# A change to a kernel

A Trainium2 kernel in Tile. Each change is traced through the code before it is run; then its result is given, and at the end why.

## The inputs

From the reference program:

~~~python
D_MODEL = 1024
BATCH = 1
SEQ = 1024
DEPTH = 2
CHUNK = 64
N_A_LAYERS = DEPTH // 2
N_B_LAYERS = DEPTH - N_A_LAYERS
GMLP_BLOCK = 128
GMLP_WIDTH = D_MODEL
GMLP_GROUPS = 8
GMLP_GROUP_DIM = GMLP_WIDTH // GMLP_GROUPS
N_HEADS = 16
HEAD_DIM = D_MODEL // N_HEADS
LEFT_CHUNKS = 8
BAND = (LEFT_CHUNKS + 1) * CHUNK
PAD = LEFT_CHUNKS * CHUNK
REL_CLIP = 128
REL_SIZE = 2 * REL_CLIP + 1
D_FF = ((8 * D_MODEL // 3 + 127) // 128) * 128
CONV_WIDTH = 3
EPS = 1e-6
NEG_INF = -1e30
kernel_name = "hybrid_gmlp_chunkattn_yoco_convffn"
_drawn_inputs = setup_inputs
def setup_inputs(seed: int = 0) -> dict:
    key = jax.random.key(seed)
    ks = jax.random.split(key, 20)
    nrm = lambda k, shape, s: jax.random.normal(k, shape, jnp.float32) * s
    gain = lambda k, shape: 1.0 + nrm(k, shape, 0.02)
    HD = N_HEADS * HEAD_DIM
    return {
        "x": nrm(ks[0], (BATCH, SEQ, D_MODEL), 1.0),
        "a_norm_g": gain(ks[1], (N_A_LAYERS, D_MODEL)),
        "a_w_in": nrm(ks[2], (N_A_LAYERS, D_MODEL, 2 * GMLP_WIDTH), D_MODEL ** -0.5),
        "a_v_norm_g": gain(ks[3], (N_A_LAYERS, GMLP_WIDTH)),
        "a_w_s": nrm(ks[4], (N_A_LAYERS, GMLP_GROUPS, GMLP_BLOCK, GMLP_BLOCK), GMLP_BLOCK ** -0.5),
        "a_b_s": 1.0 + nrm(ks[5], (N_A_LAYERS, GMLP_GROUPS, GMLP_BLOCK), 0.01),
        "a_w_out": nrm(ks[6], (N_A_LAYERS, GMLP_WIDTH, D_MODEL), GMLP_WIDTH ** -0.5),
        "kv_norm_g": gain(ks[7], (D_MODEL,)),
        "w_kv": nrm(ks[8], (D_MODEL, 2 * HD), D_MODEL ** -0.5),
        "b_norm_g": gain(ks[9], (N_B_LAYERS, D_MODEL)),
        "b_w_q": nrm(ks[10], (N_B_LAYERS, D_MODEL, HD), D_MODEL ** -0.5),
        "b_rel_bias": nrm(ks[11], (N_B_LAYERS, N_HEADS, REL_SIZE), 0.5),
        "b_w_o": nrm(ks[12], (N_B_LAYERS, HD, D_MODEL), HD ** -0.5),
        "f_norm_g": gain(ks[13], (DEPTH, D_MODEL)),
        "f_w_in": nrm(ks[14], (DEPTH, D_MODEL, 2 * D_FF), D_MODEL ** -0.5),
        "f_conv_w": nrm(ks[15], (DEPTH, CONV_WIDTH, 2 * D_FF), CONV_WIDTH ** -0.5),
        "f_conv_b": nrm(ks[16], (DEPTH, 2 * D_FF), 0.01),
        "f_w_down": nrm(ks[17], (DEPTH, D_FF, D_MODEL), D_FF ** -0.5),
        "final_norm_g": gain(ks[18], (D_MODEL,)),
    }
def setup_inputs(seed=0):
    import zlib
    import numpy as np
    out = dict(_drawn_inputs(seed))
    spreads = {}
    factors = {'a_norm_g': 2.825,
     'a_v_norm_g': 6.2,
     'a_b_s': 8.0,
     'kv_norm_g': 8.0,
     'b_norm_g': 8.0,
     'f_norm_g': 3.267,
     'f_conv_b': 6.822,
     'final_norm_g': 8.412,
     'b_rel_bias': 3.492}
    for name, (base, spread) in spreads.items():
        noise = np.random.default_rng([zlib.crc32(name.encode()), seed]).standard_normal(out[name].shape)
        drawn = base * np.exp(spread * noise) if base else spread * noise
        out[name] = __import__('jax').numpy.asarray(drawn.astype(out[name].dtype))
    for name, factor in factors.items():
        out[name] = (out[name] * factor).astype(out[name].dtype)
    return out
~~~

## The kernel

This version passes the check below. Parts that the changes do not touch are left out, as marked.

~~~python
from contextlib import ExitStack
import numpy as np
import concourse.bass as bass
import concourse.tile as tile
from concourse import mybir
from concourse._compat import with_exitstack
F32 = mybir.dt.float32
F32R = mybir.dt.float32r
AF = mybir.ActivationFunctionType
ALU = mybir.AluOpType
AX = mybir.AxisListType
PSUM = bass.MemoryType.PSUM
DRAM = bass.MemoryType.DRAM
P = 128
# ... lines 15 to 27 stand in the diff
C_CW = 48
C_CB = C_CW + 2 * 3 * 2 * NF
C_B256 = C_CB + 2 * 2 * NF
C_N = C_B256 + NH
def f32(ap):
    return ap.bitcast(F32)
@with_exitstack
def trunk(ctx: ExitStack, tc: tile.TileContext, x, a_win, a_wst, a_bs, a_wout, w_kv, w_q, w_o,
          f_win, f_wdown, bias, cst, consts, fgain, out):
    nc = tc.nc
    V, S, G = nc.vector, nc.scalar, nc.gpsimd
    ctx.enter_context(tc.manual_schedule(engines={mybir.EngineType.PE}))
    clock, pending, inside = [0.0], [], [False]
    def tick(n=H):
        clock[0] += max(n / 2400, 0.107) + 0.0025
        if inside[0]:
            return
        inside[0] = True
        while pending and pending[0][0] <= clock[0]:
            pending.pop(0)[2]()
        inside[0] = False
    def put_off(us, fn):
        pending.append((clock[0] + us, len(pending), fn))
        pending.sort(key=lambda e: e[0])
    def catch_up():
        while pending:
            pending.pop(0)[2]()
# ... lines 55 to 61 stand in the diff
        psum["ctx"] = ExitStack()
        psum["a"] = psum["ctx"].enter_context(tc.tile_pool(name="pj", bufs=bufs, space=PSUM, reuse_waits="tile"))
        psum["s"] = psum["ctx"].enter_context(tc.tile_pool(name="sm", bufs=4, space=PSUM, reuse_waits="tile"))
        psum["n"] = n
    def close_psum():
        psum["ctx"].close()
    def psA(name):
        return psum["a"].tile([P, psum["n"]], F32, tag="pj", name=name)
    def psS(name):
        return psum["s"].tile([P, H], F32, tag="sm", name=name)
# ... lines 72 to 80 left out
    G.memset(mhalf, -0.5)
    def col(c):
        return cc[:, c:c + 1]
    def split(hi, lo, src, eng=V):
        S.copy(hi, src)
        eng.tensor_tensor(lo, src, f32(hi), op=ALU.subtract)
    def mm3(ps, terms):
        n = len(terms)
        for i, (wh, wl, xh, xl) in enumerate(terms):
            nc.tensor.matmul(ps, wh, xh, start=i == 0, stop=False)
            tick(ps.shape[1])
            nc.tensor.matmul(ps, wl, xh, start=False, stop=False)
            tick(ps.shape[1])
# ... lines 94 to 100 stand in the diff
            G.tensor_tensor(raw, raw, cc[:, gain:gain + KD].unsqueeze(2).broadcast_to([P, KD, P]), op=ALU.mult)
        hi = pool.tile([P, KD, P], F32R, tag="whi", name="whi")
        lo = pool.tile([P, KD, P], F32R, tag="wlo", name="wlo")
        split(hi, lo, raw)
        return hi, lo
    def proj(ps, w, xs):
        for _ in products(ps, w, xs, range(KD), KD - 1):
            pass
    def products(ps, w, xs, ks, last):
        wh, wl = w
        n = ps.shape[1]
        for k in ks:
            while xs[k] is None:
                pending.pop(0)[2]()
            nc.tensor.matmul(ps, wh[:, k, :], xs[k][0], start=k == 0, stop=False)
            tick(n)
            yield
            nc.tensor.matmul(ps, wl[:, k, :], xs[k][0], start=False, stop=False)
            tick(n)
            yield
        for k in ks:
            nc.tensor.matmul(ps, wh[:, k, :], xs[k][1], start=False, stop=k == last)
            tick(n)
            yield
    class Halves:
        def __init__(self, tiles):
            self.tiles = [t.rearrange("p (k c) -> p k c", c=P) for t in tiles]
        def __getitem__(self, i):
            return self.tiles[i[1] // 4][i[0], i[1] % 4, i[2]]
    def load_w_y(src):
        raw = wr.tile([P, KD, P], F32, tag="raw", name="raw")
        nc.sync.dma_start(raw, src)
        ys = [new_y() for _ in range(2)]
        for i in range(2):
            split(*ys[i], raw.rearrange("p k c -> p (k c)")[:, halves[i]])
        return tuple(Halves(t) for t in zip(*ys))
    def rstd_of(ms, n, pool):
        v = pool.tile([P, NB], F32, tag="st", name="st")
        r = pool.tile([P, NB], F32, tag="st", name="st")
        V.tensor_scalar(v[:, :n], ms, EPS, None, op0=ALU.add)
        G.tensor_tensor(r[:, :n], v[:, :n], mhalf[:, :n], op=ALU.pow)
        return r
    def spread(r, pool):
        dg = pool.tile([P, 4, P], F32, tag="f", name="dg")
        V.tensor_tensor(dg, ident.unsqueeze(1).broadcast_to([P, 4, P]),
                        r[:, 0:4].unsqueeze(2).broadcast_to([P, 4, P]), op=ALU.mult)
        bc = psS("bc")
# ... lines 148 to 154 stand in the diff
            S.activation(a, h, AF.Square)
        else:
            sq = pool.tile([P, H], F32, tag="f", name="sq")[:, 0:h.shape[1]]
            S.activation(sq, h, AF.Square)
            (V if m % 2 else G).tensor_tensor(a, a, sq, op=ALU.add)
    def rstd_rows(acc, pool, n=4):
        pm = psS("pm")
        for i in range(n):
            for j in range(2):
                nc.tensor.matmul(pm[:, i:i + 1], acc[j][:, i * P:(i + 1) * P], mean1, start=j == 0, stop=j == 1)
        return rstd_of(pm[:, 0:n], n, pool)
    def new_y():
        return yp.tile([P, H], F32R, tag="yh", name="yh"), yp.tile([P, H], F32R, tag="yl", name="yl")
    def norm_tile(h, bc, k, gain, pool):
        y = pool.tile([P, H], F32, tag="f", name="y")
        if gain is None:
            V.tensor_tensor(y, h, bc, op=ALU.mult)
        else:
            V.scalar_tensor_tensor(y, h, col(gain + k), bc, op0=ALU.mult, op1=ALU.mult)
        yh, yl = new_y()
        split(yh, yl, y, V if k % 2 else G)
        return yh, yl
# ... lines 177 to 200 stand in the diff
        wsh = a1.tile([P, KD, P], F32R, name="wsh")
        wsl = a1.tile([P, KD, P], F32R, name="wsl")
        bsb = a1.tile([P, KD, P], F32, name="bsb")
        def load_x(t):
            hs = halves[t]
            st = a2.tile([P, 4], F32, tag="xst", name="xst")
            st2 = a2.tile([P, 4, 2], F32, tag="xst2", name="xst2")
            xs = []
            for i in range(4):
                x2 = []
                for j in range(2):
                    x2.append(a8.tile([P, H], F32, tag="x", name="xt"))
                xs.append(x2)
# ... lines 214 to 221 left out
            def part(k):
                hk = h[k][:, hs]
                yh, yl = ys[t][k] = new_y()
# ... lines 225 to 235 left out
        def first_rstd(r):
            rb = a2.tile([P, H], F32, tag="rb", name="rb")
            S.copy(rb, spread(r, npl))
            return rb
        def gate(ys, rb, w):
# ... lines 241 to 256 left out
            for g in range(KD):
# ... lines 258 to 266 left out
                put_off(2.2, lambda g=g, vT=vT: value(g, vT))
            gs = [None] * KD
            def spatial(g, u):
                vn = npl.tile([P, H], F32, tag="f", name="vn")
                V.tensor_tensor(vn.rearrange("p (n c) -> p n c", c=P), vs[g].rearrange("p (n c) -> p n c", c=P),
                                vr[0][:, 0:4].unsqueeze(2).broadcast_to([P, 4, P]), op=ALU.mult)
                vh = a2.tile([P, H], F32R, tag="vh", name="vh")
                vl = a2.tile([P, H], F32R, tag="vl", name="vl")
                split(vh, vl, vn)
                put_off(1.5 + 1.5 * (g == 0), lambda: mix(g, u, vh, vl))
            def mix(g, u, vh, vl):
                sp = psS("sp")
# ... lines 279 to 285 stand in the diff
                V.tensor_tensor(s, s, u, op=ALU.mult)
                gh = yp.tile([P, H], F32R, tag="yh", name="gh")
                gl = yp.tile([P, H], F32R, tag="yl", name="gl")
                split(gh, gl, s)
                gs[g] = (gh, gl)
            for g in range(KD):
                w = load_w(a_win[g])
                ps = psA("ups")
                proj(ps, w, ys)
                u = a2.tile([P, H], F32, tag="u", name="u")
                V.tensor_tensor(u, ps, rb[0], op=ALU.mult)
                S.activation(u, u, AF.Gelu_apprx_tanh)
                put_off(5.0 if g == 0 else 0, lambda g=g, u=u: spatial(g, u))
# ... lines 299 to 309 stand in the diff
        ys = [[None] * KD, [None] * KD]
        load, transpose, part, stats = load_x(0)
        rb0, rb1 = [], []
        with tc.manual_schedule(engines={mybir.EngineType.Activation, mybir.EngineType.DVE}):
            load(0)
            for k in range(4):
                transpose(k, psA("xT"))
            for k in range(4):
                part(k)
            w = load_w(a_win[KD])
# ... lines 320 to 326 left out
        def load_ws():
            wsf = wr.tile([P, KD, P], F32, tag="raw", name="wsf")
# ... lines 329 to 331 left out
            split(wsh, wsl, wsf)
        put_off(15, load_ws)
        gs = gate(ys[0], rb0, w)
        load, transpose, part, stats = load_x(1)
        load(0)
        load(1)
        catch_up()
        r1 = stats()
        for k in range(KD):
            put_off(2.0 * k, lambda k=k: (transpose(k, psS("xT")), part(k)))
        put_off(16, lambda: rb1.append(first_rstd(r1)))
        acc = out_a(0, gs)
# ... lines 344 to 453 stand in the diff
    h_ctx.close()
    LAST = KD - 1
    os_ = [[None] * KD, [None] * KD]
    rows = [(slice(0, 64), slice(64, P)), (slice(64, P), slice(0, 64))]
    def psO(name):
        return psum["a"].tile([P, H], F32, tag="po", name=name)
    def psP(name):
        return psum["a"].tile([P, H], F32, tag="pr", name=name)
    def load_o(k, t):
# ... lines 463 to 468 stand in the diff
        QE, QS, KM, KS = ([b1.tile([P, T], F32R, name=f"{n}{c}") for c in range(2)] for n in ("qe", "qs", "km", "ks"))
        VH, VL = ([b1.tile([P, NB, P], F32R, name=f"{n}{c}") for c in range(2)] for n in ("vh", "vl"))
        for c in range(2):
            own, oth = rows[c]
            for tl, off, tag in ((QE[c], P, "o"), (KM[c], P + T, "den")):
                for hs in halves:
                    e = b2.tile([P, H], F32, tag=tag, name="e")
                    nc.sync.dma_start(e[oth], consts[oth, off + hs.start:off + hs.stop])
                    S.copy(tl[oth, hs], e[oth])
            G.memset(f32(VH[c][:, :, oth]), 1.0)
            G.memset(f32(VL[c][:, :, oth]), 0.0)
        parts = {}
        def operand(p, what, w, t):
            hs = halves[t]
            if t == 0:
                if what == "v":
                    parts[p, what] = [b1.tile([P, NB, 64], F32R, tag=f"v{n}", name=f"v{n}") for n in ("hi", "lo")]
# ... lines 486 to 495 stand in the diff
            if what == "q":
                S.mul(hi[:, hs], ps, 0.125)
                V.scalar_tensor_tensor(lo[:, hs], ps, 0.125, f32(hi[:, hs]), op0=ALU.mult, op1=ALU.subtract)
            elif what == "k":
                S.copy(hi[:, hs], ps)
                V.tensor_tensor(lo[:, hs], ps, f32(hi[:, hs]), op=ALU.subtract)
            else:
                vT = b2.tile([P, H], F32, tag="vT", name="vT")
                S.copy(vT, ps)
                put_off(1.2, lambda: transpose_v(vT, t, hi, lo))
        def heads():
            order = [(p, what) for p in range(1, KD) for what in ("q", "k", "v")]
            w = weights(*order[0])
            for n, (p, what) in enumerate(order):
                nw = weights(*order[n + 1]) if n + 1 < len(order) else None
# ... lines 511 to 513 left out
        def transpose_v(vT, t, hi, lo):
# ... lines 515 to 519 left out
            for c, vh, vl in ((0, VH[0][:, ns, 0:64], VL[0][:, ns, 0:64]), (1, hi[:, ns, :], lo[:, ns, :])):
                src = ptv[:, :, rows[c][0]]
# ... lines 522 to 534 left out
        class Max:
            def __init__(self, hd):
                self.hd, self.c = hd, hd % 2
                self.bt = b2.tile([P, 512], F32, tag="bias", name="bias")
                nc.sync.dma_start(self.bt, bias[hd])
                self.ma = b2.tile([P, NB], F32, tag="ma", name="ma")
                self.mb = b2.tile([P, NB], F32, tag="mb", name="mb")
            def block(self, b):
                c, bt, ma, mb = self.c, self.bt, self.ma, self.mb
                q = QE[c][:, b * P:(b + 1) * P]
                n2 = 1 if b == 0 else 2
                k0 = max(b - 4, 0)
                ps = psS("mx")[:, 0:n2 * P]
                nc.tensor.matmul(ps, q, KM[c][:, (b + 1 - n2) * P:(b + 1) * P], start=True, stop=True)
                tick(ps.shape[1])
                junk = b1.tile([P, 2 * P], F32, tag="junk", name="junk")
                V.tensor_tensor_reduce(junk[:, :n2 * P], ps, bt[:, 512 - n2 * P:512], 1.0, -3e38, op0=ALU.add, op1=ALU.max,
                                       accum_out=mb[:, b:b + 1])
                if b >= 2:
                    ps = psS("mx")[:, 0:(b - 1 - k0) * P]
                    nc.tensor.matmul(ps, q, KM[c][:, k0 * P:(b - 1) * P], start=True, stop=True)
                    tick(ps.shape[1])
                    V.reduce_max(ma[:, b:b + 1], ps, axis=AX.X)
                if b == NB - 1:
                    V.scalar_tensor_tensor(mb[:, 2:], ma[:, 2:], col(C_B256 + self.hd), mb[:, 2:], op0=ALU.add, op1=ALU.max)
# ... lines 560 to 566 left out
        class Head:
            def __init__(self, hd, bt, done):
                self.hd, self.c, self.bt, self.done = hd, hd % 2, bt, done
                self.po = [None, None]
                self.p = {}
# ... lines 572 to 601 left out
            def value(self, kb):
# ... lines 603 to 605 left out
                for t, (a, b) in enumerate(((q0, min(lo_end, H)), (max(q0, H), lo_end))):
# ... lines 607 to 612 left out
                    last = kb == (NB - 1 if t else 3)
# ... lines 614 to 621 left out
        class Pair:
            def __init__(self, p):
                self.p = p
                self.o, self.den = [None, None], [None, None]
            def done(self, c, t, po):
# ... lines 627 to 635 left out
                V.reciprocal(den, den)
                V.tensor_tensor(o, o, den, op=ALU.mult)
                if p == LAST:
                    oh = yp.tile([P, H], F32R, tag="yh", name="oh")
                    ol = yp.tile([P, H], F32R, tag="yl", name="ol")
                    split(oh, ol, o)
                    os_[t][p] = (oh, ol)
                    return
                oh = b1.tile([P, H], F32R, tag="oh", name="oh")
                ol = b1.tile([P, H], F32R, tag="ol", name="ol")
# ... lines 646 to 661 stand in the diff
            put_off(4.0 + 0.6 * b, lambda b=b: mx.block(b))
        put_off(10.5, mx.row)
        fill = heads()
        while pending:
            next(fill)
        def output(todo):
            for m, w, bank in todo:
                ps = bank("wo")
                yield from products(ps, w, os_[0], range(LAST), None)
                outs.append((m, w, ps))
        outs, head, waiting = [], None, []
        blocks = {2: (0, 1), 3: (2, 3), 4: (4, 5), 5: (6,), 6: (7,)}
        for s in range(NH * NB):
# ... lines 675 to 696 left out
            waiting.append((head, i))
# ... lines 698 to 703 left out
            if hd + 1 < NH:
                if i == 1:
                    mx = Max(hd + 1)
                for b in blocks.get(i, ()):
                    mx.block(b)
            if len(waiting) > LAG:
                h0, b = waiting.pop(0)
                h0.value(b)
            for _ in range(n - n // 2):
                next(fill, None)
            if i == NB - 1 and mx:
                mx.row()
        for h0, b in waiting:
            h0.value(b)
        for _ in fill:
            pass
# ... lines 720 to 760 stand in the diff
                for j in range(2):
                    put_off(0.6 * (2 * i + j), lambda i=i, j=j: rows(r, i, j))
        def rows(r, i, j):
            ts = slice(c0 + i * P, c0 + (i + 1) * P)
# ... lines 765 to 775 stand in the diff
    return w.reshape(KD, P, -1, P).transpose(2, 1, 0, 3)
def _cols(v):
    return v.reshape(-1, P).T
def _constants():
    c = np.zeros((P, P + 2 * T), np.float32)
    c[:, :P] = np.eye(P, dtype=np.float32)
# ... lines 782 to 818 left out
def kernel(**inputs):
# ... lines 820 to 823 left out
    for name, a in arrays_of(inputs).items():
        a = np.ascontiguousarray(a)
        arrays[f"in_{name}"] = a
        args.append(nc.dram_tensor(f"in_{name}", a.shape, mybir.dt.from_np(a.dtype), kind="ExternalInput").ap())
    args.append(nc.dram_tensor("out_0", (T, D), F32, kind="ExternalOutput").ap())
# ... lines 829 to 832 left out
~~~

## The check

Each version is built for the chip and then run in the instruction-level simulator with its race detector on. The run must end, and the outputs must be finite and agree with the reference within bounds. A version can fail by a data race, a semaphore race, a deadlock, NaN or inf, wrong values, a read of memory that it has not written, or a refusal by the build. The simulator fills memory that was never written with NaN and refuses most reads of bytes that still belong to an earlier tile. Tile gives a tile its slot at its first write; tiles of one tag take their slots in the order in which the code first writes them, while other ready work may be reordered; a deadlock over slots is found when the kernel is built.

## Change 1, to the kernel above

~~~diff
--- before.py
+++ after.py
@@ -15,13 +15,13 @@
 T = 1024
 D = 1024
 H = 512
+Q = 256
 KD = D // P
 NB = T // P
 FF = 2816
 NF = FF // P
 NH = 16
 LAG = 2
-GROUP = 2
 EPS = 1e-6
 NEG = -1e30
 C_AG, C_VG, C_KVG, C_BG, C_FG = 0, 8, 16, 24, 32
@@ -55,7 +55,6 @@
     cp = ctx.enter_context(tc.tile_pool(name="cp", bufs=1))
     yp = ctx.enter_context(tc.tile_pool(name="yp", bufs=16))
     wr = ctx.enter_context(tc.tile_pool(name="wr", bufs=3))
-    wp = ctx.enter_context(tc.tile_pool(name="wp", bufs=2))
     dp = ctx.enter_context(tc.tile_pool(name="dp", bufs=1, space=DRAM))
     psum = {}
     def open_psum(n, bufs):
@@ -94,7 +93,9 @@
         for i, (wh, wl, xh, xl) in enumerate(terms):
             nc.tensor.matmul(ps, wh, xl, start=False, stop=i == n - 1)
             tick(ps.shape[1])
-    def load_w(src, gain=None, pool=wp):
+    wps = []
+    def load_w(src, gain=None, pool=None):
+        pool = pool or wps[-1]
         raw = wr.tile([P, KD, P], F32, tag="raw", name="raw")
         nc.sync.dma_start(raw, src)
         if gain is not None:
@@ -148,7 +149,7 @@
         nc.tensor.matmul(bc, ones, dg.rearrange("p a b -> p (a b)"), start=True, stop=True)
         return bc
     def new_acc(pool):
-        return [pool.tile([P, H], F32, tag="acc", name="acc", bufs=4) for _ in range(2)]
+        return [pool.tile([P, H], F32, tag="acc", name="acc", bufs=2) for _ in range(2)]
     def square_sum(acc, h, m, pool):
         a = acc[m % 2][:, 0:h.shape[1]]
         if m < 2:
@@ -177,24 +178,105 @@
     def new_h(pool):
         return [pool.tile([P, T], F32, name=f"h{k}") for k in range(KD)]
     halves = [slice(0, H), slice(H, T)]
-    def norm(h, acc, t, gain, ys):
+    def norm(h, r, t, ys):
+        bc = spread(r, npl)
+        def tile_k(k):
+            ys[t][k] = norm_tile(h[k][:, halves[t]], bc, k, None, npl)
+        for k in range(KD):
+            put_off(0.9 * k, lambda k=k: tile_k(k))
+    L, R = slice(0, Q), slice(Q, H)
+    class Right:
+        def __init__(self, h, t, gain, temp):
+            self.h, self.hs, self.gain, self.temp = h, halves[t], gain, temp
+            self.d, self.b, self.t = {}, {}, {}
+        def scale(self, r):
+            self.bc = npl.tile([P, H], F32, tag="bc", name="bc", bufs=1)
+            S.copy(self.bc, spread(r, npl))
+        def put(self, k, src, names, eng):
+            y = new_y()
+            split(*y, src, eng)
+            for n, c in zip(names, (L, R)):
+                self.d[n, k] = tuple(a[:, c] for a in y)
+        def first(self, k):
+            y = [self.temp(i) for i in range(2)]
+            for i in range(2):
+                V.scalar_tensor_tensor(y[i], self.h[k + 4 * i][:, self.hs], col(self.gain + k + 4 * i), self.bc,
+                                       op0=ALU.mult, op1=ALU.mult)
+            tb, t3 = self.temp(2), self.temp(3)
+            V.tensor_tensor(tb[:, L], y[0][:, R], y[0][:, L], op=ALU.subtract)
+            V.tensor_tensor(tb[:, R], y[1][:, R], tb[:, L], op=ALU.subtract)
+            G.tensor_tensor(t3[:, L], y[1][:, R], y[0][:, R], op=ALU.subtract)
+            G.tensor_tensor(t3[:, R], y[1][:, L], tb[:, R], op=ALU.subtract)
+            if k % 2 == 0:
+                self.b[k // 2] = new_y()
+            b = tuple(a[:, R if k % 2 else L] for a in self.b[k // 2])
+            split(*b, y[0][:, L])
+            self.d["B11", k] = b
+            self.put(k, tb, ("T1", "T2"), V)
+            self.t[k] = y[1], t3
+        def second(self, k):
+            y1, t3 = self.t.pop(k)
+            self.put(k, y1, ("B21", "B22"), V)
+            self.put(k, t3, ("T3", "T4"), G if k % 2 else V)
+        def get(self, name, k):
+            while (name, k) not in self.d:
+                pending.pop(0)[2]()
+            return self.d[name, k]
+    def left(src, pool):
+        raw = []
+        for a in src:
+            raw.append(wr.tile([P, KD, P], F32, tag="raw", name="raw"))
+            nc.sync.dma_start(raw[-1], a)
+        (a11, a12), (a21, a22) = ([a.rearrange("p k c -> p (k c)")[:, hs] for hs in halves] for a in raw)
+        d = {}
+        def new(x, y, op):
+            r = pool.tile([P, H], F32, tag="s", name="s", bufs=3)
+            G.tensor_tensor(r, x, y, op=op)
+            return r
+        def put(name, src, eng=V):
+            hi, lo = (pool.tile([P, H], F32R, tag=n, name=n, bufs=8) for n in ("uh", "ul"))
+            split(hi, lo, src, eng)
+            d[name] = tuple(a.rearrange("p (k c) -> p k c", c=P) for a in (hi, lo))
+        s1 = new(a21, a22, ALU.add)
+        put("A11", a11)
+        s2 = new(s1, a11, ALU.subtract)
+        put("S2", s2)
+        put("S1", s1)
+        s3 = new(a11, a21, ALU.subtract)
+        put("A12", a12)
+        s4 = new(a12, s2, ALU.subtract)
+        put("S3", s3)
+        put("A22", a22, G)
+        put("S4", s4, G)
+        return d
+    def block(ps, a, right, name, start=True):
+        wh, wl = a
+        y = [right.get(name, k) for k in range(4)]
+        for k in range(4):
+            nc.tensor.matmul(ps, wh[:, k, :], y[k][0], start=start and k == 0, stop=False, skip_group_check=True)
+            tick(Q)
+            nc.tensor.matmul(ps, wl[:, k, :], y[k][0], start=False, stop=False, skip_group_check=True)
+            tick(Q)
+        for k in range(4):
+            nc.tensor.matmul(ps, wh[:, k, :], y[k][1], start=False, stop=k == 3, skip_group_check=True)
+            tick(Q)
+    def ahead(h, acc, gain, temp):
+        right, rs = Right(h, 0, gain, temp), []
         def means():
-            r = rstd_rows(acc, npl)
-            def scale():
-                bc = spread(r, npl)
-                def tile_k(k):
-                    ys[t][k] = norm_tile(h[k][:, halves[t]], bc, k, gain, npl)
-                for k in range(KD):
-                    put_off(0.9 * k, lambda k=k: tile_k(k))
-            put_off(2.5, scale)
+            rs.append(rstd_rows(acc, npl))
+            put_off(2.5, lambda: right.scale(rs[0]))
+            for k in range(4):
+                put_off(3.5 + 2.5 * k, lambda k=k: right.first(k))
         put_off(3.5, means)
+        return right, rs
     h_ctx = ExitStack()
     hp = h_ctx.enter_context(tc.tile_pool(name="hp", bufs=1, reuse_waits="tile"))
     npool_ctx = ExitStack()
     npl = npool_ctx.enter_context(tc.tile_pool(name="npl", bufs=4, reuse_waits="tile"))
     h = new_h(hp)
     open_psum(H, 4)
-    ysf = [[None] * KD, [None] * KD]
+    wp_ctx = ExitStack()
+    wps.append(wp_ctx.enter_context(tc.tile_pool(name="wp", bufs=2, reuse_waits="tile")))
     with tc.tile_pool(name="a1", bufs=1, reuse_waits="tile") as a1, \
             tc.tile_pool(name="a2", bufs=2, reuse_waits="tile") as a2, \
             tc.tile_pool(name="a8", bufs=8, reuse_waits="tile") as a8:
@@ -279,7 +361,7 @@
                 for i in range(4):
                     c = slice(i * P, (i + 1) * P)
                     mm3(sp[:, c], [(vh[:, c], vl[:, c], wsh[:, g, :], wsl[:, g, :])])
-                s = npl.tile([P, H], F32, tag="s", name="s", bufs=2)
+                s = a2.tile([P, H], F32, tag="s", name="s")
                 V.scalar_tensor_tensor(s.rearrange("p (n c) -> p n c", c=P), sp.rearrange("p (n c) -> p n c", c=P),
                                        col(C_VG + g), bsb[:, g, :].unsqueeze(1).broadcast_to([P, 4, P]),
                                        op0=ALU.mult, op1=ALU.add)
@@ -299,11 +381,12 @@
             return gs
         def out_a(t, gs):
             hs = halves[t]
-            acc = new_acc(npl)
             for m in range(KD):
                 w = load_w(a_wout[m])
                 ps = psA("ops")
                 proj(ps, w, gs)
+                if m == 0:
+                    acc = new_acc(npl)
                 V.tensor_tensor(h[m][:, hs], ps, h[m][:, hs], op=ALU.add)
                 square_sum(acc, h[m][:, hs], m, npl)
             return acc
@@ -344,110 +427,161 @@
         catch_up()
         gs = gate(ys[1], rb1, None)
         catch_up()
-        norm(h, acc, 0, C_FG, ysf)
+        right, rs = ahead(h, acc, C_FG, lambda i: a8.tile([P, H], F32, tag="v", name="t") if i % 2 else
+                          npl.tile([P, H], F32, tag="f", name="t"))
         acc = out_a(1, gs)
-        norm(h, acc, 1, C_FG, ysf)
+        put_off(3.5, lambda: rs.append(rstd_rows(acc, npl)))
+        for k in range(4):
+            right.second(k)
+    wp_ctx.close()
     close_psum()
-    open_psum(T, 2)
-    def ffn(l, h, ys, pieces, after):
-        with tc.tile_pool(name=f"f3_{l}", bufs=3, reuse_waits="tile") as f3:
-            def up(j):
-                cs = [part * NF + j for part in range(2)]
-                ps = [psA("aps") for _ in cs]
-                ws = [load_w(f_win[l, c]) for c in cs]
-                a = [f3.tile([P, T], F32, tag="a", name="a") for part in range(2)]
-                if j < NF - 1:
-                    gh, gl, dh, dl = (f3.tile([P, T], F32R, tag=n, name=n) for n in ("gh", "gl", "dh", "dl"))
-                    g2, d2 = ([(a[:, hs], b[:, hs]) for hs in halves] for a, b in ((gh, gl), (dh, dl)))
+    open_psum(H, 4)
+    def ffn(l, h, right, rs, pieces, after):
+        NP = NF // 2
+        with tc.tile_pool(name=f"f1_{l}", bufs=1, reuse_waits="tile") as f1, \
+                tc.tile_pool(name=f"f2_{l}", bufs=2, reuse_waits="tile") as f2, \
+                tc.tile_pool(name=f"f4_{l}", bufs=4, reuse_waits="tile") as f4:
+            carry = f1.tile([P, 2 * NF, 2], F32, name="carry")
+            G.memset(carry, 0.0)
+            order = [(t, q, part) for t in range(2) for q in range(NP) for part in range(2)]
+            def weights(u):
+                t, q, part = order[u]
+                c = part * NF + 2 * q
+                return left([f_win[l, c], f_win[l, c + 1]], f4)
+            def conv(c, C):
+                a = f4.tile([P, H], F32, tag="a", name="a")
+                cw = C_CW + (l * 3) * 2 * NF + c
+                S.activation(a, C[:, 2:], AF.Identity, bias=col(C_CB + l * 2 * NF + c), scale=col(cw + 2 * 2 * NF))
+                for d in (1, 2):
+                    V.scalar_tensor_tensor(a, C[:, 2 - d:2 - d + H], col(cw + (2 - d) * 2 * NF), a, op0=ALU.mult, op1=ALU.add)
+                return a
+            def new_c(c):
+                C = f2.tile([P, H + 2], F32, tag=f"c{c % 2}", name="c")
+                G.tensor_copy(C[:, 0:2], carry[:, c, :])
+                return C
+            def keep(c, C):
+                G.tensor_copy(carry[:, c, :], C[:, H:])
+            groups = {}
+            def down_w(q, i):
+                raw = wr.tile([P, 2, H], F32, tag="raw", name="draw")
+                nc.sync.dma_start(raw, f_wdown[l, 2 * q * P:(2 * q + 2) * P, halves[i]].rearrange("(j p) c -> p j c", p=P))
+                d = []
+                for j in range(2):
+                    d.append(tuple(f4.tile([P, H], F32R, tag=f"{n}{i}", name=n, bufs=2) for n in ("dh", "dl")))
+                    split(*d[j], raw[:, j, :], G if i else V)
+                return d
+            def down(t, q, m, c0=0, c1=H):
+                gs, ds = groups[t, q]
+                ps = psS("dps")[:, 0:c1 - c0]
+                ms = slice(m % 4 * P, (m % 4 + 1) * P)
+                mm3(ps, [tuple(a[:, ms] for a in ds[m // 4][j]) + tuple(a[:, c0:c1] for a in gs[j]) for j in range(2)])
+                hm = h[m][:, t * H + c0:t * H + c1]
+                V.tensor_tensor(hm, ps, hm, op=ALU.add)
+                return hm
+            late = []
+            def finish():
+                while late:
+                    late.pop(0)()
+            def unit(u, w, right, chunks):
+                t, q, part = order[u]
+                chunks = list(chunks)
+                def chunk():
+                    if chunks:
+                        down(*chunks.pop(0))
+                cs = [part * NF + 2 * q + i for i in range(2)]
+                C = [new_c(c) for c in cs]
+                x, y = psA("x")[:, L], psA("y")[:, L]
+                block(x, w["A11"], right, "B11")
+                p1, u2, u3 = (f1.tile([P, Q], F32, tag=n, name=n) for n in ("p1", "u2", "u3"))
+                S.copy(p1, x)
+                block(y, w["S2"], right, "T2")
+                V.tensor_tensor(u2, y, p1, op=ALU.add)
+                finish()
+                z = psA("z")[:, L]
+                block(z, w["S1"], right, "T1")
+                chunk()
+                block(x, w["A12"], right, "B21", start=False)
+                S.copy(C[0][:, 2:2 + Q], x)
+                block(y, w["S3"], right, "T3", start=False)
+                V.tensor_tensor(u3, y, p1, op=ALU.add)
+                V.tensor_tensor(C[1][:, 2 + Q:], z, u3, op=ALU.add)
+                chunk()
+                chunk()
+                v = psA("v")[:, L]
+                block(v, w["A22"], right, "T4")
+                V.tensor_tensor(C[1][:, 2:2 + Q], v, u3, op=ALU.add)
+                chunk()
+                def last():
+                    block(z, w["S4"], right, "B22", start=False)
+                    V.tensor_tensor(C[0][:, 2 + Q:], z, u2, op=ALU.add)
+                    if t == 0:
+                        for c, a in zip(cs, C):
+                            keep(c, a)
+                    convs[part] = [conv(c, a) for c, a in zip(cs, C)]
+                    if part == 1:
+                        gs = []
+                        for i, (a, b) in enumerate(zip(*convs)):
+                            S.activation(b, b, AF.Silu)
+                            V.tensor_tensor(a, a, b, op=ALU.mult)
+                            g = new_y() if i else tuple(f2.tile([P, H], F32R, tag=n, name=n) for n in ("gh", "gl"))
+                            split(*g, a, G)
+                            gs.append(g)
+                        groups[t, q] = gs, [down_w(q, 0)]
+                late.append(last)
+            convs = [None, None]
+            w = weights(0)
+            for u, (t, q, part) in enumerate(order):
+                if part == 0:
+                    chunks = [(t, q - 2, m) for m in range(4, 8)] if q >= 2 else []
                 else:
-                    g2, d2 = [None] * 2, [None] * 2
-                def conv(part, t0, t1):
-                    cw = C_CW + (l * 3) * 2 * NF + cs[part]
-                    p_, a_ = ps[part], a[part]
-                    S.activation(a_[:, t0:t1], p_[:, t0:t1], AF.Identity, bias=col(C_CB + l * 2 * NF + cs[part]),
-                                 scale=col(cw + 2 * 2 * NF))
-                    for d in (1, 2):
-                        b = max(t0, d)
-                        V.scalar_tensor_tensor(a_[:, b:t1], p_[:, b - d:t1 - d], col(cw + (2 - d) * 2 * NF), a_[:, b:t1],
-                                               op0=ALU.mult, op1=ALU.add)
-                def gated(t0, t1):
-                    hs = slice(t0, t1)
-                    S.activation(a[1][:, hs], a[1][:, hs], AF.Silu)
-                    V.tensor_tensor(a[0][:, hs], a[0][:, hs], a[1][:, hs], op=ALU.mult)
-                    if j == NF - 1:
-                        g2[t0 // H] = new_y()
-                        split(*g2[t0 // H], a[0][:, hs])
-                    else:
-                        split(gh[:, hs], gl[:, hs], a[0][:, hs])
-                def load_d():
-                    raw = wr.tile([P, D], F32, tag="raw", name="draw")
-                    nc.sync.dma_start(raw, f_wdown[l, j * P:(j + 1) * P, :])
-                    if j < NF - 1:
-                        split(dh, dl, raw)
-                    else:
-                        for i in range(2):
-                            d2[i] = new_y()
-                            split(*d2[i], raw[:, halves[i]])
-                if j in (0, NF - 1):
-                    for t in range(2):
-                        if t == 1 and j == NF - 1:
-                            load_d()
-                        for part in range(2):
-                            proj(ps[part][:, halves[t]], ws[part], ys[t])
-                            conv(part, t * H, t * H + H)
-                        gated(t * H, t * H + H)
-                else:
-                    for part in range(2):
-                        for t in range(2):
-                            proj(ps[part][:, halves[t]], ws[part], ys[t])
-                        conv(part, 0, T)
-                    gated(0, T)
-                if j < NF - 1:
-                    load_d()
-                return d2, g2
-            def down(group, m, hs):
-                ps = psS("dps")[:, 0:hs.stop - hs.start]
-                ms = slice(m % 4 * P, (m % 4 + 1) * P)
-                t = hs.start // H
-                ts = slice(hs.start - t * H, hs.stop - t * H)
-                mm3(ps, [tuple(d[:, ms] for d in d2[m // 4]) + tuple(g[:, ts] for g in g2[t]) for d2, g2 in group])
-                V.tensor_tensor(h[m][:, hs], ps, h[m][:, hs], op=ALU.add)
-            group, ready = [], None
-            for j in range(NF):
-                group.append(up(j))
-                if j == NF - 1:
-                    group = ready + group
-                elif ready and j < NF - 2:
+                    chunks = [(t, q - 1, m) for m in range(4)] if 1 <= q < NP - 1 else []
+                nw = weights(u + 1) if u + 1 < len(order) else None
+                unit(u, w, right, chunks)
+                w = nw
+                if part == 0 and q > 0:
+                    groups[t, q - 1][1].append(down_w(q - 1, 1))
+                if (q, part) != (NP - 1, 1):
+                    continue
+                down(t, q - 1, 0)
+                finish()
+                if t == 0:
+                    right = Right(h, 1, C_FG + l * KD, lambda i: f4.tile([P, H], F32, tag="a", name="t") if i % 2 else
+                                  npl.tile([P, H], F32, tag="f", name="t"))
+                    right.scale(rs[1])
+                    for k in range(4):
+                        put_off(3.0 * k, lambda k=k, r=right: (r.first(k), r.second(k)))
+                for m in range(1, KD):
+                    down(t, q - 1, m)
+                groups[t, q][1].append(down_w(q, 1))
+                for n, hs in enumerate(pieces):
+                    if hs.start // H != t:
+                        continue
+                    acc = new_acc(npl)
                     for m in range(KD):
-                        for hs in halves:
-                            down(ready, m, hs)
-                    ready = None
-                if len(group) == GROUP and j < NF - 1:
-                    group, ready = [], group
-            for n, hs in enumerate(pieces):
-                acc = new_acc(npl)
-                for m in range(KD):
-                    down(group, m, hs)
-                    square_sum(acc, h[m][:, hs], m, npl)
-                after(n, acc)
-    ysb = [[None] * KD, [None] * KD]
-    ffn(0, h, ysf, halves, lambda t, acc: norm(h, acc, t, None, ysb))
-    ys = ysb
+                        square_sum(acc, down(t, q, m, hs.start - t * H, hs.stop - t * H), m, npl)
+                    after(n, acc)
+    def weights(p, what, pool=None):
+        return load_w(w_q[p] if what == "q" else w_kv[p + (KD if what == "v" else 0)],
+                      C_BG if what == "q" else C_KVG, pool)
+    rb = []
+    def before_b(n, acc):
+        put_off(3.5, lambda: rb.append(rstd_rows(acc, npl)))
+        if n == 1:
+            catch_up()
+    ffn(0, h, right, rs, halves, before_b)
+    ys = [[None] * KD, [None] * KD]
     hsave = dp.tile([KD, P, T], F32, name="hsave")
     osave = dp.tile([2, KD, P, T], F32, name="osave")
-    def weights(p, what, pool=wp):
-        return load_w(w_q[p] if what == "q" else w_kv[p + (KD if what == "v" else 0)],
-                      C_BG if what == "q" else C_KVG, pool)
-    wv_ctx = ExitStack()
-    w2 = {"q": weights(0, "q"), "k": weights(0, "k"),
-          "v": weights(0, "v", wv_ctx.enter_context(tc.tile_pool(name="wv", bufs=1, reuse_waits="tile")))}
-    ps2, psv = psA("qk"), psA("v")
-    ps2 = {"q": ps2[:, 0:H], "k": ps2[:, H:T], "v": psv[:, 0:H]}
-    for what in "qkv":
-        proj(ps2[what], w2[what], ys[0])
-    proj(psv[:, H:T], w2["v"], ys[1])
-    wv_ctx.close()
-    catch_up()
+    with tc.tile_pool(name="wv", bufs=3, reuse_waits="tile") as wv:
+        ps2 = {}
+        w2 = {what: weights(0, what, wv) for what in "qkv"}
+        for t in range(2):
+            put_off(2.5 * t, lambda t=t: norm(h, rb[t], t, ys))
+        for t in range(2):
+            for what in "qkv":
+                ps2[what, t] = psA(what) if t == 0 or what == "q" else psS(what)
+                proj(ps2[what, t], w2[what], ys[t])
+        catch_up()
     for k in range(KD):
         nc.scalar.dma_start(hsave[k], h[k])
     npool_ctx.close()
@@ -463,6 +597,8 @@
         os_[t][k] = oh, ol = new_y()
         nc.sync.dma_start(f32(oh), osave[0, k, :, halves[t]])
         nc.sync.dma_start(f32(ol), osave[1, k, :, halves[t]])
+    wp_ctx = ExitStack()
+    wps.append(wp_ctx.enter_context(tc.tile_pool(name="wp", bufs=2, reuse_waits="tile")))
     with tc.tile_pool(name="b1", bufs=1, reuse_waits="tile") as b1, \
             tc.tile_pool(name="b2", bufs=2, reuse_waits="tile") as b2, \
             tc.tile_pool(name="b3", bufs=3, reuse_waits="tile") as b3:
@@ -486,10 +622,8 @@
                 else:
                     parts[p, what] = [b2.tile([P, T], F32R, tag=f"t{n}", name=f"t{n}") for n in ("hi", "lo")]
             hi, lo = parts[p, what]
-            if p == t == 0:
-                ps = ps2[what]
-            elif p == 0 and what == "v":
-                ps = psv[:, H:T]
+            if p == 0:
+                ps = ps2[what, t]
             else:
                 ps = psP("qkv")
                 yield from products(ps, w, ys[t], range(KD), LAST)
@@ -646,16 +780,13 @@
                 split(oh, ol, o)
                 nc.sync.dma_start(osave[0, p, :, halves[t]], f32(oh))
                 nc.sync.dma_start(osave[1, p, :, halves[t]], f32(ol))
-        def first(what, t):
-            for _ in operand(0, what, w2[what], t):
-                pass
-        for what, t in (("q", 0), ("k", 0), ("v", 0), ("v", 1)):
-            first(what, t)
+        for what in "qkv":
+            for t in range(2):
+                for _ in operand(0, what, None, t):
+                    pass
         catch_up()
         close_psum()
         open_psum(H, 2)
-        first("q", 1)
-        first("k", 1)
         stage(0)
         mx = Max(0)
         for b in range(NB):
@@ -720,41 +851,56 @@
         for _ in output(todo[3:]):
             pass
         catch_up()
+    wp_ctx.close()
     hp = ctx.enter_context(tc.tile_pool(name="hp2", bufs=1, reuse_waits="tile"))
     npl = ctx.enter_context(tc.tile_pool(name="npl2", bufs=4, reuse_waits="tile"))
     h = new_h(hp)
     for k in range(KD):
         nc.scalar.dma_start(h[k], hsave[k])
-    ys = [[None] * KD, [None] * KD]
-    with tc.tile_pool(name="wo", bufs=KD - 2, reuse_waits="tile") as wop:
-        ws = [w for _, w, _ in outs] + [load_w(w_o[m], pool=wop) for m in range(6, KD)]
-        for t in range(2):
-            acc = new_acc(npl)
-            for m in range(KD):
-                if t == 0 and m < len(outs):
-                    ps = outs[m][2]
-                    for _ in products(ps, ws[m], os_[0], [LAST], LAST):
-                        pass
-                    if m == 5:
-                        for k in range(LAST):
-                            load_o(k, 1)
-                        ws[2:6] = [load_w(w_o[i], pool=wop) for i in range(2, 6)]
-                else:
-                    ps = psP("wo")
-                    proj(ps, ws[m], os_[t])
-                V.tensor_tensor(h[m][:, halves[t]], ps, h[m][:, halves[t]], op=ALU.add)
-                square_sum(acc, h[m][:, halves[t]], m, npl)
-            norm(h, acc, t, C_FG + KD, ys)
+    with tc.tile_pool(name="wo", bufs=6, reuse_waits="tile") as wop, \
+            tc.tile_pool(name="w4", bufs=8, reuse_waits="tile") as w4:
+        first = {m: (w, ps) for m, w, ps in outs}
+        ws = {}
+        def residual(t, i, m, ps, acc):
+            hm = h[m][:, halves[t]]
+            V.tensor_tensor(hm, ps, hm, op=ALU.add)
+            square_sum(acc, hm, i, npl)
+        acc = new_acc(npl)
+        for i, m in enumerate((2, 3, 4, 5, 0, 1)):
+            if i < 4:
+                ws[(0, 1, 6, 7)[i]] = load_w(w_o[(0, 1, 6, 7)[i]], pool=wop)
+            w, ps = first[m]
+            for _ in products(ps, w if i < 4 else ws[m], os_[0], [LAST], LAST):
+                pass
+            residual(0, i, m, ps, acc)
+            if i == 3:
+                for k in range(LAST):
+                    load_o(k, 1)
+        for i, m in enumerate((6, 7)):
+            ps = psP("wo")
+            proj(ps, ws[m], os_[0])
+            residual(0, 6 + i, m, ps, acc)
+        right, rs = ahead(h, acc, C_FG + KD, lambda i: w4.tile([P, H], F32, tag="v", name="t") if i % 2 else
+                          npl.tile([P, H], F32, tag="f", name="t"))
+        order = (0, 1, 6, 7, 2, 3, 4, 5)
+        for i, m in enumerate(order):
+            if i < 4:
+                ws[order[4 + i]] = load_w(w_o[order[4 + i]], pool=wop)
+            ps = psP("wo")
+            proj(ps, ws[m], os_[1])
+            if i == 0:
+                acc = new_acc(npl)
+            residual(1, i, m, ps, acc)
+        put_off(3.5, lambda: rs.append(rstd_rows(acc, npl)))
+        for k in range(4):
+            right.second(k)
     close_psum()
-    open_psum(T, 2)
+    open_psum(H, 4)
     pieces = [slice(0, H), slice(H, H + 2 * P), slice(H + 2 * P, T)]
-    fg = []
     def final(n, acc):
         c0, nt = pieces[n].start, (pieces[n].stop - pieces[n].start) // P
-        if not fg:
-            for j in range(2):
-                fg.append(yp.tile([P, H], F32, tag="yl", name="fg"))
-                nc.scalar.dma_start(fg[j], fgain[halves[j]].partition_broadcast(P))
+        fg = wr.tile([P, D], F32, tag="raw", name="fg")
+        nc.sync.dma_start(fg, fgain.partition_broadcast(P))
         def means():
             r = rstd_rows(acc, npl, nt)
             for i in range(nt):
@@ -765,11 +911,11 @@
             ps = psS("fin")
             for k in range(4):
                 nc.tensor.transpose(ps[:, k * P:(k + 1) * P], h[j * 4 + k][:, ts], ident)
-            o = yp.tile([P, H], F32, tag="yh", name="o")
-            V.scalar_tensor_tensor(o, ps, r[:, i:i + 1], fg[j], op0=ALU.mult, op1=ALU.mult)
+            o = yp.tile([P, H], F32, tag="yh", name="o") if n else npl.tile([P, H], F32, tag="f", name="o")
+            V.scalar_tensor_tensor(o, ps, r[:, i:i + 1], fg[:, halves[j]], op0=ALU.mult, op1=ALU.mult)
             nc.sync.dma_start(out[ts, halves[j]], o)
         put_off(3.5, means)
-    ffn(1, h, ys, pieces, final)
+    ffn(1, h, right, rs, pieces, final)
     catch_up()
     close_psum()
 def _pack(w):
~~~

### Trace

1. The hunks in order.
- Constants: `Q = 256` in, `GROUP` out. The permanent `wp` pool becomes scoped through `wps`.
- `load_w` defaults to `wps[-1]`; `acc` goes from 4 to 2 slots.
- `norm` takes a ready `r`. New: `Right`, `left`, `block`, `ahead`.
- `s` in `mix` moves to `a2`; `out_a` makes `acc` after the first `proj`.
- `ffn` is rewritten with seven block products per pair of channel tiles. PSUM goes from `open_psum(T, 2)` to `open_psum(H, 4)`.
- The first q/k/v projections use six banks and a `wv` pool. A second `wp` is opened and closed.
- The output projection is reordered; `final` takes `fg` from `wr`.

2. Algebra. `left` gives A11, A12 from tile c and A21, A22 from c+1. `Right.first` gives T1 = B12-B11, T2 = B22-T1, T3 = B22-B12, and `t3[:, R]` = B21-T2.
- x = A11·B11 + A12·B21 is C11.
- u2 = S2·T2 + p1, and u3 adds S3·T3.
- z = S1·T1, so z+u3 is C22. v+u3 is C21, where the reversed sign of T4 matches the plus.
- z then gains S4·B22, and z+u2 is C12.
All four blocks are right; the names in `put(k, tb, ("T1", "T2"), V)` and its siblings follow the halves.

3. PSUM. Each of x, y, z, v is a [128,512] tile of which 256 columns are used, so one bank each; 4 `pj` + 4 `sm` = 8. Does `start=False` after a finished, read group still add? By the Trainium skill, a matmul without first_mm adds where the bit is set; ScalarE and VectorE accesses do not change the bits, and a synchronised read of a partial sum is allowed. No other group uses that bank before release. The p1 copy, the u2 read and the C22 read come before the next accumulation in code, so Tile orders them. Closed.

4. The late z product. Unit u leaves `last` in `late`; unit u+1 runs it after its x and y. Live `pj` banks then: z(u), x, y; the new z is the fourth at most. Closed.

5. `u2` has one slot in `f1`. Unit u+1 codes `V.tensor_tensor(u2, y, p1, op=ALU.add)` before `finish()`, whose `V.tensor_tensor(C[0][:, 2 + Q:], z, u2, op=ALU.add)` reads the old u2. Is this a cycle?
- The new write waits for the old read. The old read needs S4·B22 on PE, which follows block(y, S2) and does not need the new u2.
- Only PE is held to code order here, so the old read can go first on VectorE as ready work.
- PE first depends on the new u2 at `block(y, w["S3"], ...)`, after S4. No cycle.

6. Weights. `uh`/`ul` have 8 slots, 7 per unit, and `weights(u + 1)` is coded before unit u. At u = 0, A11' takes the eighth slot; S2' follows A11's release, S1' follows S2's, and so on to S4' after A22. Within a half, A11'' of unit u+2 waits for A11', released in unit u+1. The waiting copies on ScalarE can be passed by `S.copy(p1, x)`. `s` has 3 slots: s4 needs one after s1's last read, `put("S1", s1)`, which precedes it. `raw`: two for the weights, a third for `down_w`, whose targets are already free. It closes.

7. Down groups, NP = 11. Group q appears in `finish` of unit (q+1, 0).
- Its m 0..3 run in (q+1, 1), and d1 is appended after (q+1, 0).
- Its m 4..7 run in (q+2, 0), with four `chunk()` calls for four chunks.
- q=10, part 1 has none: `down(t, 9, 0)`, `finish()`, then m=1..7, then group 10.
- Each `dh0` holds one group (2 slots, j=0,1). d0(10) is coded before down(9,1..3) have read d0(9); those PE reads do not need d0(10), so it merely waits.
`gh` has two live groups in two slots.

8. `yh`/`yl`, 16 slots. One `Right` takes 4·3 + 2 = 14; two live groups each add one: exactly 16. At t=0's end the new `Right` is first written after `finish()` coded the last reads of the old. In block A, 8 gs + 6 from `first` = 14, and `second` comes after `out_a`. The temps held are y1 and t3 for four k: 8 in `a8` tag `v`, 8 slots. All fit.

9. Halo. `carry` is memset, `keep` writes columns H and H+1 of C at t=0, and t=1 reads them after the t=0 `finish()`. Conv reads columns 0..513, of which 0:2, 2:258 and 258:514 are written for both C. C has 2 slots per parity, read one unit later. No unwritten byte is read.

10. h in half 1. `first` reads h half 1 while t=0 downs write only half 0. `rs[1]` comes from a callback at 3.5 us, long past. `st` has 4 slots: rs[0] and rs[1] take v and r each, and the next `rstd_of` follows rs[1]'s spread. Fine.

11. `acc` with 2 slots. In `out_a` a proj lasts 24·0.216 = 5.2 us, beyond the 3.5 us of `means`, so the old reads are coded first. In the last FFN, pieces 1 and 2 are adjacent: acc of piece 2 is coded at about 0.66 us, before the `means` of piece 1. Its writes wait. The `sq` tiles for m=2..5 fill the four `f` slots, but the downs and the `pm` matmul need neither `f` nor the new acc; `sm` slots free through the h add. `pm` then reads the old acc and frees it.

12. First q/k/v. `pj`: q0, k0, v0, q1; `sm`: k1, v1 and the two spreads: 4 each. `before_b` ends in `catch_up()`, so `rb` holds both entries. Weights are passed in `wv`; no closed `wp` is used.

13. Output projection. Does `wp_ctx.close()` strand weights in `outs`? m=0,1 use `ws[m]` reloaded into `wop`; m=2..5 use the earlier w. The lines that place them are left out. The removed code kept only 0 and 1 past t=0 and reloaded 2..5, and `load_w_y` puts weights into `yp`; with `wp` at two slots, this fits 0 and 1 in `wp` and 2..5 in `yp`. `wop`: 8 loads, 6 slots; the seventh is coded after ws[0]'s last use. `load_o` after i=3 follows the reads of 2..5.

14. Space in `ffn`, bytes. h 32768, yp 65536, wr 12288, npl 14464, f1 3424, f2 about 16448, f4 63488: 208416, plus `cp`. Before: h, yp and wr the same, wp 16384, npl 20608, f3 61440: 209024, plus `cp`. The new total is lower.

15. Engines. GpSimd operands (h-derived y, raw, s, carry, C, `a`, `acc` and `sq` among them) are all SBUF; in `Right`, `bc` is copied out of PSUM first. Every VectorE op has at most one PSUM tensor. `fg` in `wr` is written by its DMA before `rows`.

16. Nothing found fails. The riskiest access is the single-slot `u2`, closed by S4's matmul standing before any PE work that needs the new u2. What remains is the unseen placing of `outs` and the handling of the resumed groups. The forecast is a pass.

Verdict before the run: it passes the check (chance of passing: 77 in 100).

### Result

The version passed the check.

## Why change 1 passed

A near version deadlocked:

~~~text
DeadlockException: Deadlock detected!
Tile yl_23062 (needed by I-23064, InstTensorTensor from kernel.py::85) is waiting for a slot of tag 'yl' (without tag= or offset=, a tile's tag is its name) of pool 'yp' (bufs=16); all of that tag's slots are held by fg_22597, fg_22599, yl_22358, yl_22362, yl_22366, yl_22370, yl_22403, yl_22407, yl_22411, yl_22443, yl_22447, yl_22451, yl_22455, yl_22489, yl_22493, yl_22497.
Tile c_23575 (needed by I-23576, InstTensorCopy from kernel.py::460) is waiting for a slot of tag 'c0' of pool 'f2_1' (bufs=2); all of that tag's slots are held by c_23179, c_23361.
[cut]
~~~

From that version to this one:

~~~diff
--- before.py
+++ after.py
@@ -898,11 +898,8 @@
     open_psum(H, 4)
     pieces = [slice(0, H), slice(H, H + 2 * P), slice(H + 2 * P, T)]
-    fg = []
     def final(n, acc):
         c0, nt = pieces[n].start, (pieces[n].stop - pieces[n].start) // P
-        if not fg:
-            for j in range(2):
-                fg.append(yp.tile([P, H], F32, tag="yl", name="fg"))
-                nc.scalar.dma_start(fg[j], fgain[halves[j]].partition_broadcast(P))
+        fg = wr.tile([P, D], F32, tag="raw", name="fg")
+        nc.sync.dma_start(fg, fgain.partition_broadcast(P))
         def means():
             r = rstd_rows(acc, npl, nt)
@@ -915,6 +912,6 @@
             for k in range(4):
                 nc.tensor.transpose(ps[:, k * P:(k + 1) * P], h[j * 4 + k][:, ts], ident)
-            o = yp.tile([P, H], F32, tag="yh", name="o")
-            V.scalar_tensor_tensor(o, ps, r[:, i:i + 1], fg[j], op0=ALU.mult, op1=ALU.mult)
+            o = yp.tile([P, H], F32, tag="yh", name="o") if n else npl.tile([P, H], F32, tag="f", name="o")
+            V.scalar_tensor_tensor(o, ps, r[:, i:i + 1], fg[:, halves[j]], op0=ALU.mult, op1=ALU.mult)
             nc.sync.dma_start(out[ts, halves[j]], o)
         put_off(3.5, means)
~~~

The tightest place is tag `yl` of `yp`, with 16 slots. One `Right` holds 14: three pairs from `put` for each of four k, plus one `self.b` pair per two k. `new_y() if i else ...` adds one per live group, and two groups overlap, so 16 are in use.

In the near version, `final` ran after the first half and put two `fg` tiles into `yl`, kept for every later piece. The message lists exactly `fg_22597`, `fg_22599` and 14 `yl` tiles, falling 4, 3, 4, 3 as `first` and `second` create them. The waiting `yl_23062` is likely the first group's `new_y()` in the second half: its `Right` is needed to the last unit, and `fg` to the last pieces. The `c0` wait is likely a consequence.

`fg = wr.tile([P, D], F32, tag="raw", name="fg")` takes both tiles out of `yl`. Each piece loads its own copy, freed after its rows. The same edit moves the first piece's `o` from `yh` to `f`; whether that alone was needed was not run. The deciding rule, slots per tag against live tiles, comes from the code and the message.

On a chip. No chip run of this version is shown, and a pass in the simulator leaves that open.

The trace in hindsight. Step 8 decided it: its 14 for one `Right` is confirmed by the 14 `yl` tiles in the message, while the two for the groups rest on the code. It did not say where `fg` and `o` live, though keeping `fg` out of `yl` is what holds that tag at 16. Step 6 counted `raw` without `fg`, and step 15 took `fg` only as a legality check. Step 16 named `u2` instead of the `yl` budget as the riskiest place. One clause was too wide: step 6 has the targets of `down_w` already free, but d0(10) is coded before `down(9, 1..3)` has read d0(9), and step 7 itself says that it waits. The recounted sums hold, 208416 against 209024 bytes included, the first with `f2` only approximate. Step 13 rested on left-out lines for the placing of `outs`. The pass settles that doubt and the one over resumed accumulation groups for the simulator only.

To carry over. When a change leaves a tag with no spare slot, count every long-lived tile of that tag, including constants loaded by a callback between two halves. Check which pool and tag each of those takes.
